# A change to a kernel

A Trainium2 kernel in raw Bass. Each change is traced through the code before it is run; then its result is given, and at the end why.

## The inputs

From the reference program:

~~~python
D_MODEL = 1024
BATCH = 1
SEQ = 256
DEPTH = 1
DEC_BATCH = 8
DEC_SEQ = 1
PAST_LEN = 1024
PAGE_SIZE = 128
N_HEADS = 8
QK_NOPE = 64
QK_ROPE = 32
QK_DIM = QK_NOPE + QK_ROPE
V_DIM = 64
Q_LORA = 384
KV_LORA = 256
ROPE_THETA = 10000.0
Q_BLOCK = 128
CONV_W = 3
CONV_DIM = 512
CHUNK = 128
GM_GROUPS = 8
GM_DIM = 512
GM_GROUP_DIM = GM_DIM // GM_GROUPS
N_EXPERTS = 64
TOP_K = 8
N_EXPERT_GROUPS = 8
TOPK_GROUPS = 4
D_EXPERT = 256
D_SHARED = 256
ROUTED_SCALE = 2.5
TOKEN_BLOCK = 128
N_BRANCH = 3
EPS = 1e-6
OFF_Q = 0
OFF_KV = OFF_Q + Q_LORA
OFF_KR = OFF_KV + KV_LORA
OFF_CB = OFF_KR + QK_ROPE
OFF_CC = OFF_CB + CONV_DIM
OFF_CH = OFF_CC + CONV_DIM
OFF_U = OFF_CH + CONV_DIM
OFF_V = OFF_U + GM_DIM
OFF_G = OFF_V + GM_DIM
IN_DIM = OFF_G + N_BRANCH * D_MODEL
kernel_name = "hybrid_mla_conv_gmlp_moe_adaln_step"
~~~

The reference program's inputs, by name, type and shape:

~~~text
x_prompt: float32 [1, 256, 1024]
x_sample: float32 [8, 1, 1024]
cache_kv_latent: float32 [1, 80, 128, 256]
cache_k_rope: float32 [1, 80, 128, 32]
state_conv: float32 [1, 8, 2, 512]
page_table: int32 [8, 8]
c_prompt: float32 [1, 1024]
c_sample: float32 [8, 1024]
w_ada: float32 [1, 1024, 6144]
b_ada: float32 [1, 6144]
g_norm_mix: float32 [1, 1024]
g_norm_ffn: float32 [1, 1024]
w_in: float32 [1, 1024, 6304]
g_q_lat: float32 [1, 384]
w_uq: float32 [1, 384, 8, 96]
g_kv_lat: float32 [1, 256]
w_uk: float32 [1, 256, 8, 64]
w_uv: float32 [1, 256, 8, 64]
g_qk_q: float32 [1, 96]
g_qk_k: float32 [1, 96]
w_br_a: float32 [1, 512, 1024]
w_conv: float32 [1, 3, 512]
w_br_b: float32 [1, 512, 1024]
g_v_ln: float32 [1, 512]
w_spatial: float32 [1, 8, 128, 128]
b_spatial: float32 [1, 8, 128]
w_br_c: float32 [1, 512, 1024]
w_out: float32 [1, 1024, 1024]
w_router: float32 [1, 1024, 64]
b_router: float32 [1, 64]
w_e_gate: float32 [1, 64, 1024, 256]
w_e_up: float32 [1, 64, 1024, 256]
w_e_down: float32 [1, 64, 256, 1024]
w_sh_gate: float32 [1, 1024, 256]
w_sh_up: float32 [1, 1024, 256]
w_sh_down: float32 [1, 256, 1024]
~~~

## The kernel

This version passes the check below. Parts that the changes do not touch are left out, as marked.

~~~python
from contextlib import ExitStack
import numpy as np
import concourse.bass as bass
from concourse import mybir
ALU = mybir.AluOpType
ACT = mybir.ActivationFunctionType
AX = mybir.AxisListType
F32 = mybir.dt.float32
I32 = mybir.dt.int32
RMAX = bass.bass_isa.ReduceOp.max
P = 128
D = 1024
DT = D // P
NP_ = 256
NS = 8
NT = NP_ + NS
NC = 1 + NS
H = 8
NOPE, ROPE = 64, 32
QK = NOPE + ROPE
QL, KL = 384, 256
QT, KT_ = QL // P, KL // P
CW = 512
CT = CW // P
NPG = 8
NPOOL = 80
E = 64
# ... lines 28 to 33 left out
SLOT = 8 * 768
NSLOT = 4
V_BADA, V_GMIX, V_GFFN, V_GQ, V_GKV, V_GV, V_CONV, V_W00, V_GQQ, V_GQK = 0, 48, 56, 64, 67, 69, 73, 85, 89, 90
NVEC = 91
T_Q, T_KV, T_CB, T_CC, T_CH, T_U, T_V = 0, 3, 5, 9, 13, 17, 21
NTILE = 25
# ... lines 40 to 52 stand in the diff
for _s, _c in STAGES:
    BASE[_s] = _n
    _n += _c
for _s in ("moe", "fgates", "fexp"):
    assert BASE[_s] % 4 == 0, (_s, BASE[_s])
# ... lines 58 to 70 left out
for _p in range(NPAIR):
# ... lines 72 to 76 left out
    for _m in range(4 if _p else 0):
        _use("C", _p - 1, _m)
    _use("T", _p)
    for _m in range(4 if _p else 0):
        _use("C", _p - 1, _m + 4)
for _m in range(8):
    _use("C", NPAIR - 1, _m)
assert _n == BASE["fgates"]
def turn(i, n, per):
# ... lines 86 to 96 stand in the diff
    return [n for n, _ in ITEMS[b]].index(name)
def arrival(b, name):
    return 16 * sum(d for _, d in ITEMS[b][:before(b, name) + 1])
def build(nc, A, O):
    with ExitStack() as ctx:
# ... lines 102 to 105 left out
        ring = sb("ring", [P, NSLOT, SLOT])
        xT = sb("xT", [P, DT, NT])
        hT = sb("hT", [P, DT, NT])
        sq = sb("sq", [P, DT, NT])
        pT = sb("pT", [P, NTILE, NT])
# ... lines 111 to 122 left out
        bsp = sb("bsp", [P, CT, P])
# ... lines 124 to 129 left out
        oaT = sb("oaT", [P, CT, NT])
        ptab = sb("ptab", [1, NS * NPG], I32)
# ... lines 132 to 135 left out
        olat = sb("olat", [P, KT_, H, NS])
# ... lines 137 to 141 left out
        scr = pT[:, 0:QT, :].rearrange("p t n -> p (t n)")[:, 0:512]
        qrp = pT[:, 0:QT, :].rearrange("p t n -> p (t n)")[:, 512:768].rearrange("p (q x) -> p q x", q=NS)
# ... lines 144 to 148 left out
        zp = sb("zp", [P, CT, 2 + NP_])
        zs = sb("zs", [P, CT, NS, 3])
        lg = sb("lg", [P, 3, E])
        ch = sb("ch", [P, 3, E])
# ... lines 153 to 160 left out
        kTf = kT[:].rearrange("p h t -> p (h t)")
        acts = kTf[:, 0:4 * NT].rearrange("p (a f t) -> p a f t", a=2, f=2)
# ... lines 163 to 170 left out
        sqf = sq[:].rearrange("p h t -> p (h t)")
# ... lines 172 to 179 left out
        orow = ksq[:, :, 0:KL]
        otmp = ksq[:, :, KL:KL + NG]
        xs = sqf[:, 0:2 * D].rearrange("p (a c) -> p a c", a=2)
        qTf = qT[:].rearrange("p h t -> p (h t)")
        xTs = qTf[:, 0:2 * D].rearrange("p (a k c) -> p a k c", a=2, k=DT)
        yrow = vtok[:].rearrange("p a c -> p (a c)")
        free_p = pT[:].rearrange("p t n -> p (t n)")[:, DT * NT:NTILE * NT]
# ... lines 187 to 190 left out
        actT = oaf[:, 2 * FE:3 * FE].rearrange("p (f c) -> p f c", f=FT)
        idw = oaf[:, 3 * FE:3 * FE + NT]
        gtm = ksq[:].rearrange("p a c -> p (a c)")[:, 0:3 * P].rearrange("p (j c) -> p j c", j=3)
        actg = kTf[:, 4 * NT:8 * NT].rearrange("p (a f t) -> p a f t", a=2, f=2)
# ... lines 195 to 200 stand in the diff
            n = int(np.prod(dims))
            ap = ring[:, b, at:at + n]
            if len(dims) == 2:
                return ap.rearrange("p (a b) -> p a b", a=dims[0])
            return ap.rearrange("p (a b c) -> p a b c", a=dims[0], b=dims[1])
        wuq = part(2, 0, QT, H * QK)
        wuk = part(2, QT * H * QK, KT_, H * NOPE)
        wuv = part(2, QT * H * QK + KT_ * H * NOPE, KT_, H * NOPE)
        wukT = part(3, 0, H, KL)[0:NOPE]
        wspT = part(3, H * KL, 8, P)
# ... lines 211 to 217 stand in the diff
        pC = ctx.enter_context(nc.psum_tensor("pC", [P, 512], F32))
        pD = ctx.enter_context(nc.psum_tensor("pD", [P, 512], F32))
        full = [sem(f"bank_full{i}") for i in range(4)]
        free = [sem(f"bank_free{i}") for i in range(4)]
        wgt = [sem(f"slot_filled{i}") for i in range(NSLOT)]
        used = [sem(f"slot_used{i}") for i in range(NSLOT)]
# ... lines 224 to 227 left out
        d_rows = sem("latent_rows")
# ... lines 229 to 235 left out
        s = {n: sem(n) for n in (
            "consts", "onecol", "csig", "csilu", "ada_mm", "ada", "sq1", "var1", "rs1", "h1", "in_done", "gsig",
# ... lines 238 to 240 left out
            "pv", "orow", "olat", "oa_s",
            "asc", "atr", "aout", "amx", "aexp", "anorm", "aPT", "oa", "z", "conv", "vcen", "sqv", "varv", "rsv", "vn", "vntok", "sg", "wsp",
            "merged", "x1", "sq2", "var2", "rs2", "h2", "lsig", "gates", "gatesT", "gsel", "gbc", "gbc_used",
# ... lines 244 to 255 left out
        def _(sp):
            sp.dma_start(cT[:], A["cT"]).then_inc(d_in, 16)
            sp.dma_start(vec[:], A["vec"]).then_inc(d_in, 16)
            sp.dma_start(xT[:], A["xT"]).then_inc(d_in, 16)
            sp.dma_start(ptab[:], A["ptab"]).then_inc(d_ptab, 16)
            def cols(w, c0, nc_):
                return w.rearrange("(k p) c -> p k c", p=P)[:, :, c0:c0 + nc_]
            def reuse(b, name):
                sp.wait_ge(used[b], before(b, name))
            def ada_item(x):
                b = ADA_SLOT[x]
                if x >= 4:
                    reuse(b, f"ada{x}")
                sp.dma_start(part(b, 0, DT, 512), cols(A["w_ada"], x * 512, 512)).then_inc(wgt[b], 16)
            for x in range(4):
                ada_item(x)
            reuse(0, "in0")
            sp.dma_start(part(0, 0, DT, 672), cols(A["w_in"], 0, 672)).then_inc(wgt[0], 16)
            for j, (b, name) in enumerate(((1, "cb"), (2, "cc"), (3, "ch"), (0, "u"), (1, "v"))):
                reuse(b, name)
                sp.dma_start(part(b, 0, DT, 512), cols(A["w_in"], 672 + j * 512, 512)).then_inc(wgt[b], 16)
            ada_item(4)
            reuse(2, "mla")
            sp.dma_start(wuq, A["w_uq"]).then_inc(wgt[2], 16)
            sp.dma_start(wuk, A["w_uk"]).then_inc(wgt[2], 16)
            sp.dma_start(wuv, A["w_uv"]).then_inc(wgt[2], 16)
            for x in range(5, 12):
                ada_item(x)
            reuse(3, "late")
            sp.dma_start(wukT, A["w_ukT"]).then_inc(wgt[3], 16)
            sp.dma_start(wspT, A["wspT"]).then_inc(wgt[3], 16)
            sp.wait_ge(d_ptab, 16)
            def page(x):
                return sp.value_load(ptab[0:1, bass.ds(x, 1)], min_val=0, max_val=NPOOL - 1)
            with sp.Fori(0, NS // 2) as i:
                for b in range(2):
                    sp.wait_ge(used[b], i + before(b, "pages"))
# ... lines 293 to 308 stand in the diff
                    sp.dma_start(part(2 + hf, y * CT * 512, CT, 512), A[f"w_br_{x}"].rearrange("(k p) c -> p k c", p=P)
                                 [:, :, hf * 512:(hf + 1) * 512]).then_inc(wgt[2 + hf], 16)
# ... lines 311 to 319 stand in the diff
            out_w(0)
            def expert(b, g, u, d, wd):
                gu = part(b, 0, DT, 2 * FE)
                sp.dma_start(gu[:, :, 0:FE], g.rearrange("(k p) c -> p k c", p=P)).then_inc(wgt[b], 16)
                sp.dma_start(gu[:, :, FE:2 * FE], u.rearrange("(k p) c -> p k c", p=P)).then_inc(wgt[b], 16)
                sp.dma_start(part(b, 2 * DT * FE, FT, D), d.rearrange("(k p) c -> p k c", p=P)).then_inc(wd, 16)
            def one(w, e):
# ... lines 327 to 337 stand in the diff
                reuse(b, "exp")
                routed(b, b)
            with sp.Fori(1, E // 4) as i:
                for b0 in (0, 2):
                    for b in (b0, b0 + 1):
                        sp.wait_ge(used[b], i * 2 + (before(b, "exp") - 1))
                        gu = part(b, 0, DT, 2 * FE)
                        for u, w in enumerate(("w_e_gate", "w_e_up")):
                            sp.dma_start(gu[:, :, u * FE:(u + 1) * FE], one(w, i * 4 + b)
                                         .rearrange("(k p) c -> p k c", p=P)).then_inc(wgt[b], 16)
                    for b in (b0, b0 + 1):
                        sp.wait_ge(used[b], i * 2 + before(b, "exp"))
                        sp.dma_start(part(b, 2 * DT * FE, FT, D), one("w_e_down", i * 4 + b)
                                     .rearrange("(k p) c -> p k c", p=P)).then_inc(wgd[b], 16)
            sp.wait_ge(s["flag"], 1)
            with sp.If(sp.value_load(flag[0:1, 0:1], min_val=0, max_val=1) >= 1):
                with sp.Fori(0, E // 4) as i:
                    for b in range(4):
                        sp.wait_ge(used[b], i + (before(b, "exp") + 2 * (E // 4)))
                        routed(b, i * 4 + b)
            sp.wait_ge(s["yout"], 1)
            sp.dma_start(O["yT"], hT[:]).then_inc(d_y, 16)
            sp.wait_ge(d_y, 16)
            sp.wait_ge(d_out, 16 * 4)
            sp.wait_ge(d_vout, 16 * 2)
        @block.gpsimd
        def _(pool):
            nc.gpsimd.memset(csig[:], 0.0).then_inc(s["consts"], 1)
            pool.dma_start(fold[:], A["fold"]).then_inc(d_fold, 16)
# ... lines 367 to 372 left out
            for t, n in ((ident, "ident"), (swapm, "swapm"), (cosT, "cosT"), (sinT, "sinT"), (mask, "mask"),
                         (bsp, "bsp"),
                         (brou, "brou"), (wrou, "w_router"), (fold2, "fold2")):
                pool.dma_start(t[:], A[n]).then_inc(d_late, 16)
            pool.dma_start(zs[:, :, :, 0:2], A["stateT"]).then_inc(d_late, 16)
            pool.wait_ge(d_late, 16 * 10)
            pool.wait_ge(wgt[3], arrival(3, "late"))
# ... lines 380 to 382 left out
            pool.dma_start(O["ckvT"], pT[:, T_KV:T_KV + KT_, :]).then_inc(d_out, 16)
# ... lines 384 to 386 left out
            for t, n in ((toki[:], "toki"), (tri, "tri"), (iota, "iota")):
                pool.dma_start(t, A[n]).then_inc(d_tabs, 16)
            pool.wait_ge(s["z"], 1)
            pool.dma_start(O["convP"], zp[:, :, NP_:NP_ + 2]).then_inc(d_out, 16)
            pool.dma_start(O["convS"], zs[:, :, :, 1:3]).then_inc(d_out, 16)
# ... lines 392 to 404 stand in the diff
            pool.wait_ge(s["h2tok"], 6)
            for j, m in enumerate((P, P, NS)):
                pool.dma_start(h2rows[j * P:j * P + m, :], h2tok[0:m, j, :]).then_inc(d_tok, 16)
            pool.wait_ge(s["pmax"], 1)
            nc.gpsimd.partition_all_reduce(pall[:], pmax[:], P, RMAX).then_inc(s["pall"], 1)
            pool.wait_ge(d_tok, 16 * 3)
            def gather(q, i):
# ... lines 412 to 416 left out
                nc.gpsimd.indirect_dma_start(
                    out=xs[:, q % 2, :], out_offset=None, in_=h2rows,
                    in_offset=bass.IndirectOffsetOnAxis(ap=idx[:, q % 2:q % 2 + 1], axis=0)).then_inc(d_x[q % 2], 16)
# ... lines 420 to 426 left out
        def _(pe):
            def enter(n, i=None, per=0):
                b, k = bank(n)
                if i is not None:
                    pe.wait_ge(free[b], i * (per // 4) + k)
                elif k:
                    pe.wait_ge(free[b], k)
                return bk[b]
            def through(n, b):
                pe.wait_ge(full[n % 4], n // 4 + 1)
                pe.sem_inc(used[b], 1)
            def mm(out, lhsT, rhs, start, stop):
                return nc.tensor.matmul(out, lhsT, rhs, start=start, stop=stop)
            def sumsq(stage, src, nt, kp=P):
                n = BASE[stage]
                t = enter(n)
# ... lines 443 to 445 left out
            def ada_item(x):
                b = ADA_SLOT[x]
                n = BASE["ada0"] + x if x < 4 else BASE[f"ada{x - x % 2}"] + x % 2
                t = enter(n)
                pe.wait_ge(wgt[b], arrival(b, f"ada{x}"))
                w = part(b, 0, DT, 512)
# ... lines 452 to 455 left out
                through(n, b)
# ... lines 457 to 476 left out
            sumsq("norm1", sq, DT)
            pe.wait_ge(s["h1"], 2)
            pe.wait_ge(wgt[0], arrival(0, "in0"))
            w = part(0, 0, DT, 672)
            for m in range(6):
                n = BASE["in0"] + m
                t = enter(n)
                for k in range(DT):
                    if m < 5:
                        last = mm(t[:, 0:NT], w[:, k, m * P:(m + 1) * P], hT[:, k, :], k == 0, k == DT - 1)
                    else:
                        last = mm(t[NOPE:QK, 0:NT], w[:, k, 640:672], hT[:, k, :], k == 0, k == DT - 1)
                last.then_inc(full[n % 4], 1)
            through(n, 0)
            for c, (b, name) in enumerate(((1, "cb"), (2, "cc"), (3, "ch"), (0, "u"), (1, "v"))):
                pe.wait_ge(wgt[b], arrival(b, name))
# ... lines 493 to 509 left out
            pe.wait_ge(wgt[2], arrival(2, "mla"))
# ... lines 511 to 538 left out
            def keys(q, js):
                b = q % 2
                pe.wait_ge(wgt[b], (q // 2) * (16 * NPG) + arrival(b, "pages"))
# ... lines 542 to 574 left out
            mm(t[:, 0:H * NS], ones[0:QK, :], sq[0:QK, 0, 0:H * NS], True, True).then_inc(full[n % 4], 1)
            pe.wait_ge(s["qsg"], 1)
            pe.wait_ge(wgt[3], arrival(3, "late"))
# ... lines 578 to 588 left out
            def scores(q):
                b = q % 2
                n = BASE[f"ksc{q}"]
                t = enter(n)
                pe.wait_ge(wgt[b], (q // 2) * (16 * NPG) + arrival(b, "pages"))
# ... lines 594 to 600 left out
            def scores_fold(q):
                n = BASE[f"ksc{q}"]
# ... lines 603 to 608 left out
            def a_scores(h):
# ... lines 610 to 612 left out
                mm(pB[:, P:3 * P], qT[0:QK, h, P:NP_], kT[0:QK, h, 0:NP_], True, True).then_inc(s["asc"], 1)
# ... lines 614 to 620 left out
            def a_values(h):
                o = 64 * (h % 2)
                pe.wait_ge(s["aPT"], h + 1)
                if h:
                    pe.wait_ge(s["oa"], h)
# ... lines 626 to 629 left out
            def gmlp(step_):
                n = BASE[step_]
                if step_ == "vmean":
                    t = enter(n)
                    for k in range(CT):
                        last = mm(t[:, 0:NT], ones[:], pT[:, T_V + k, :], k == 0, k == CT - 1)
                    last.then_inc(full[n % 4], 1)
                elif step_ == "vvar":
                    pe.wait_ge(s["sqv"], 1)
                    sumsq("vvar", vsq, CT)
                elif step_ == "vtr":
                    pe.wait_ge(s["vn"], 1)
                    for b in range(2):
                        n = BASE["vtr"] + b
                        t = enter(n)
                        for k in range(CT):
                            last = nc.tensor.transpose(t[:, k * P:(k + 1) * P], vn[:, k, b * P:(b + 1) * P], ident[:])
                        last.then_inc(full[n % 4], 1)
                else:
                    pe.wait_ge(s["wsp"], 1)
                    pe.wait_ge(s["vntok"], 2)
                    for c in range(CT):
                        n = BASE["spat"] + c
                        t = enter(n)
# ... lines 654 to 659 left out
                    through(n, 3)
# ... lines 661 to 663 left out
            pe.sem_inc(used[0], 1)
            for q in range(NS):
                a_scores(q)
                if q + 1 < NS:
                    scores(q + 1)
                    keys(q + 1, range(0, 4))
                    scores_fold(q + 1)
                a_transpose(q)
# ... lines 672 to 684 stand in the diff
                        q = 4 * g + o
                        last = mm([pC, pD][g][32 * o:32 * o + H, 0:KL], sp_[:, q, j, :], pgR[q][:, j, :],
# ... lines 687 to 693 stand in the diff
                t = enter(n)
                pe.wait_ge(s["orow"], 4 * g + 4)
                for k in range(KT_):
                    last = nc.tensor.transpose(t[:, k * P:(k + 1) * P], orow[:, g, k * P:(k + 1) * P], ident[:])
                last.then_inc(full[n % 4], 1)
            pe.wait_ge(s["olat"], 2)
            for c in range(CT):
                n = BASE["uvs"] + c
                t = enter(n)
                for o in range(2):
                    h = 2 * c + o
                    for k in range(KT_):
                        last = mm(t[o * 64:(o + 1) * 64, 0:NS], wuv[:, k, h * NOPE:(h + 1) * NOPE], olat[:, k, h, :],
# ... lines 707 to 734 stand in the diff
                                  src[b][:, k, :], k == 0, k == CT - 1)
                    last.then_inc(full[n % 4], 1)
                if m % 4 == 3:
                    through(n, 2 + hf)
            pe.wait_ge(s["merged"], DT)
            for m in range(DT):
                b = 2 + m // 4
                if m % 4 == 0:
                    pe.wait_ge(wgt[b], arrival(b, f"out{m // 4}"))
                n = BASE["out"] + m
                t = enter(n)
                for k in range(DT):
                    last = mm(t[:, 0:NT], part(b, 0, DT, 512)[:, k, (m % 4) * P:(m % 4 + 1) * P], mg[:, k, :],
                              k == 0, k == DT - 1)
                last.then_inc(full[n % 4], 1)
                if m % 4 == 3:
                    through(n, b)
            pe.wait_ge(s["sq2"], 1)
            sumsq("norm2", sq, DT)
            pe.wait_ge(s["h2"], 2)
            for j, m in enumerate((P, P, NS)):
                n = BASE["rout"] + j
                t = enter(n)
                for k in range(DT):
                    last = mm(t[0:m, 0:E], hT[:, k, j * P:j * P + m], wrou[:, k, :], k == 0, k == DT - 1)
                last.then_inc(full[n % 4], 1)
            for j, m in enumerate((P, P, NS)):
                for hf in range(2):
                    n = BASE["h2tr"] + 2 * j + hf
                    t = enter(n)
                    for k in range(4):
                        last = nc.tensor.transpose(t[0:m, k * P:(k + 1) * P], hT[:, 4 * hf + k, j * P:j * P + m], ident[:])
                    last.then_inc(full[n % 4], 1)
            def dense_up(b, n0, i):
                w = part(b, 0, DT, 2 * FE)
                for f in range(FT):
                    for u in range(2):
                        n = n0 + 2 * f + u
                        t = enter(n, i, 48)
                        for k in range(DT):
                            c0 = u * FE + f * P
                            last = mm(t[:, 0:NT], w[:, k, c0:c0 + P], hT[:, k, :], k == 0, k == DT - 1)
                        last.then_inc(full[n % 4], 1)
            def dense_down(b, n0, i, par):
                w = part(b, 2 * DT * FE, FT, D)
                for m in range(DT):
                    n = n0 + m
                    t = enter(n, i, 48)
# ... lines 783 to 789 left out
                pe.sem_inc(used[b], 1)
            pe.wait_ge(wgt[2], arrival(2, "shared"))
            dense_up(2, BASE["shgu"], None)
            pe.wait_ge(s["gates"], 1)
            pe.wait_ge(d_tabs, 16 * 3)
            n = BASE["pos"]
            t = enter(n)
            for j, m in enumerate((P, P, NS)):
                for i in range(j + 1):
                    kk = (P, P, NS)[i]
                    last = mm(t[0:m, j * E:(j + 1) * E], (ones if i < j else tri)[0:kk, 0:m], ch[0:kk, i, :],
# ... lines 801 to 803 left out
            dense_down(2, BASE["shdn"], None, 1)
            for n in range(BASE["pad"], BASE["pad"] + PAD):
                enter(n)
# ... lines 807 to 812 left out
            def gates_tr(q, i):
# ... lines 814 to 816 left out
                for j, m in enumerate((P, P, NS)):
# ... lines 818 to 828 left out
            def up(p, i):
# ... lines 830 to 832 left out
                for b in sl:
                    pe.wait_ge(wgt[b], turn(i, arrival(b, "exp") + 32 * (p // 2), 16))
# ... lines 835 to 846 left out
            def down(p, i):
# ... lines 848 to 851 left out
                for hf in range(2):
# ... lines 853 to 857 left out
                    last.then_inc(s[f"dn{hf}"], 1)
                pe.wait_ge(s["dn1"], turn(i, p + 1, 1))
                for b in sl:
                    pe.sem_inc(used[b], 1)
# ... lines 862 to 870 left out
            def pair(p, i=None):
# ... lines 872 to 879 left out
                for x in range(2):
                    pe.sem_inc(used[2 * (p % 2) + x], 1)
# ... lines 882 to 896 left out
            with pe.If(pe.value_load(flag[0:1, 0:1], min_val=0, max_val=1) >= 1):
# ... lines 898 to 906 left out
                with pe.Fori(0, E // 4) as i:
                    for b in range(4):
                        par = b % 2
                        n0 = BASE["fexp"] + 12 * b
                        pe.wait_ge(wgt[b], i * 32 + (arrival(b, "exp") + 32 * (E // 4)))
# ... lines 912 to 918 left out
        def _(act):
            chain = [0]
            def link(ins):
                chain[0] += 1
                ins.then_inc(c_act, 1)
                act.wait_ge(c_act, chain[0])
            def fulls(n):
                b, k = bank(n)
                act.wait_ge(full[b], k + 1)
                return bk[b]
            act.wait_ge(d_in, 16 * 3)
            act.wait_ge(s["consts"], 1)
            nc.scalar.activation(csig[:, :, 0:NC], cT[:], ACT.Sigmoid).then_inc(s["csig"], 1)
            nc.scalar.activation(sq[:], xT[:], ACT.Square).then_inc(s["sq1"], 1)
# ... lines 933 to 942 left out
            for m in range(5):
                n = BASE["in0"] + m
                t = fulls(n)
                nc.scalar.activation(pT[:, m, :], t[:, 0:NT], ACT.Copy).then_inc(free[n % 4], 1)
# ... lines 947 to 953 left out
            nc.scalar.activation(sq[:, 0:QT + KT_, :], pT[:, T_Q:T_Q + QT + KT_, :], ACT.Square).then_inc(s["sqq"], 1)
            for j in range(20):
                n = BASE["in1"] + j
                t = fulls(n)
                nc.scalar.activation(pT[:, T_CB + j, :], t[:, 0:NT], ACT.Copy).then_inc(free[n % 4], 1)
# ... lines 959 to 967 left out
            for h in range(H):
                n = BASE["q"] + h
                t = fulls(n)
# ... lines 971 to 974 left out
            for h in range(H):
                n = BASE["k"] + h
                t = fulls(n)
# ... lines 978 to 983 left out
            nc.scalar.activation(sq[0:QK, :, :], kT[0:QK, :, :], ACT.Square).then_inc(s["sqh"], 1)
            ada_rows((10, 11))
            for b in range(2):
                n = BASE["v"] + b
                t = fulls(n)
# ... lines 989 to 991 left out
            def squares(q, js):
                for j in js:
                    n = BASE[f"know{q}"] + j if q or j < 4 else BASE["know0b"] + j - 4
                    t = fulls(n)
# ... lines 996 to 1005 left out
            nc.scalar.activation(pT[0:QK, T_CC:T_CC + H, :], qT[0:QK, :, :], ACT.Square).then_inc(s["sqh"], 1)
# ... lines 1007 to 1010 left out
            def score_rows(q):
                n = BASE[f"ksc{q}"]
                t = fulls(n)
# ... lines 1014 to 1017 left out
            for q in range(NS):
# ... lines 1019 to 1029 left out
                if h:
                    act.wait_ge(s["aout"], h)
                nc.scalar.activation(aPT, pC[:, 0:3 * P], ACT.Copy).then_inc(s["aPT"], 1)
                if q + 1 < NS:
                    squares(q + 1, (4, 5, 6, 7))
# ... lines 1035 to 1047 stand in the diff
                        nc.scalar.activation(vntok[:, b, :], t[:], ACT.Copy).then_inc(s["vntok"], 1)
                        act.wait_ge(s["vntok"], b + 1)
# ... lines 1050 to 1058 stand in the diff
                    nc.scalar.activation(orow[32 * o:32 * o + H, g, :], [pC, pD][g][32 * o:32 * o + H, 0:KL], ACT.Copy
                                         ).then_inc(s["orow"], 1)
            for c in range(CT):
                n = BASE["uvs"] + c
                t = fulls(n)
# ... lines 1064 to 1078 stand in the diff
            nc.scalar.activation(rstd[:], rstd[:], ACT.Sqrt).then_inc(s["rs2"], 1)
            for j, m in enumerate((P, P, NS)):
                n = BASE["rout"] + j
                t = fulls(n)
                nc.scalar.activation(lg[0:m, j, :], t[0:m, 0:E], ACT.Sigmoid).then_inc(s["lsig"], 1)
                act.wait_ge(s["lsig"], j + 1)
                act.sem_inc(free[n % 4], 1)
            for j, m in enumerate((P, P, NS)):
                for hf in range(2):
                    n = BASE["h2tr"] + 2 * j + hf
                    t = fulls(n)
                    nc.scalar.activation(h2tok[0:m, j, hf * 512:(hf + 1) * 512], t[0:m, :], ACT.Copy
                                         ).then_inc(s["h2tok"], 1)
                    act.wait_ge(s["h2tok"], 2 * j + hf + 1)
# ... lines 1093 to 1106 left out
            silu(BASE["shgu"], 1, None, 0)
            for n in range(BASE["pad"], BASE["pad"] + PAD):
# ... lines 1109 to 1116 left out
            def tokens_e(q, i):
                for hf in range(2):
                    n = USE["X", q, hf]
                    empty(n, i, xTs[:, q % 2, 4 * hf:4 * hf + 4, :], bk[n % 4][:].rearrange("p (k c) -> p k c", k=4))
# ... lines 1121 to 1141 left out
            with act.If(act.value_load(flag[0:1, 0:1], min_val=0, max_val=1) >= 1):
                n = BASE["fgates"]
                t = fulls(n)
# ... lines 1145 to 1154 left out
        def _(dve):
            chain = [0, c_dve]
            def link(ins):
                chain[0] += 1
                ins.then_inc(chain[1], 1)
                dve.wait_ge(chain[1], chain[0])
            def fulls(n):
                b, k = bank(n)
                dve.wait_ge(full[b], k + 1)
                return bk[b]
# ... lines 1165 to 1171 left out
            def rows(ap, k):
# ... lines 1173 to 1192 left out
            def modulate(dst, j, rs, done):
# ... lines 1194 to 1200 left out
                V.tensor_tensor(dst[:, :, NP_:NT], dst[:, :, NP_:NT], ada[:, j, :, 1:NC], ALU.add).then_inc(done, 1)
# ... lines 1202 to 1235 left out
            V.tensor_copy(kT[R, :, :], rows(krT[R, 1, :], H)).then_inc(s["kfull"], 1)
# ... lines 1237 to 1246 left out
            def page_sums(q, js):
                for j in js:
                    dve.wait_ge(s["ksq"], NPG * q + j + 1)
                    V.tensor_reduce(out=kss[:, q, j, :], in_=ksq[:, j % 2, :].rearrange("p (h d) -> p h d", h=H),
                                    op=ALU.add, axis=AX.X).then_inc(s["ksq_used"], 1)
            def head_var(stage, x):
                n = BASE[stage]
                t = fulls(n)
                link(V.tensor_scalar(hinv[:, x, :], t[0:H, 0:NT], 1.0 / QK, EPS, ALU.mult, ALU.add))
# ... lines 1256 to 1258 left out
            def head_norm(stage, dst, g):
                for h in range(H):
                    n = BASE[stage] + h
                    t = fulls(n)
# ... lines 1263 to 1273 left out
            link(V.tensor_tensor(sq[0:QK, 0, 0:H * NS].rearrange("p (h s) -> p h s", h=H), qT[0:QK, :, NP_:NT],
# ... lines 1275 to 1282 left out
            t = fulls(n)
# ... lines 1284 to 1286 left out
            t = fulls(n)
# ... lines 1288 to 1293 left out
            def conv(k):
                out = pT[:, T_CC:T_CC + CT, :]
                w = [vec[:, V_CONV + j * CT + k:V_CONV + j * CT + k + 1] for j in range(3)]
                V.tensor_scalar(out[:, k, 0:NP_], zp[:, k, 0:NP_], w[0], None, ALU.mult)
                link(V.tensor_scalar(out[:, k, NP_:NT], zs[:, k, :, 0], w[0], None, ALU.mult))
                for j in (1, 2):
                    V.scalar_tensor_tensor(out=out[:, k, 0:NP_], in0=zp[:, k, j:j + NP_], scalar=w[j],
                                           in1=out[:, k, 0:NP_], op0=ALU.mult, op1=ALU.add)
                    link(V.scalar_tensor_tensor(out=out[:, k, NP_:NT], in0=zs[:, k, :, j], scalar=w[j],
                                                in1=out[:, k, NP_:NT], op0=ALU.mult, op1=ALU.add))
                link(V.tensor_tensor(pT[:, T_CB + k, :], pT[:, T_CB + k, :], out[:, k], ALU.mult))
            def rotary_squares(q):
                b = q % 2
                dve.wait_ge(wgt[b], (q // 2) * (16 * NPG) + arrival(b, "pages"))
# ... lines 1308 to 1310 left out
                link(V.tensor_reduce(out=krss[:, q, :], in_=krsq, op=ALU.add, axis=AX.X))
            rotary_squares(0)
            for q in range(NS):
# ... lines 1314 to 1316 left out
                dve.wait_ge(s["asc"], h + 1)
                link(V.tensor_tensor(am, pB[:, 0:3 * P], mask[:], ALU.add))
# ... lines 1319 to 1327 left out
                V.tensor_scalar(aP[:, 0:P], aP[:, 0:P], arc[:, 0:1], None, ALU.mult)
                V.tensor_scalar(aP[:, P:3 * P], aP[:, P:3 * P], arc[:, 1:2], None, ALU.mult).then_inc(s["anorm"], 1)
                if q + 1 < NS:
                    page_sums(q + 1, range(2, NPG))
# ... lines 1332 to 1346 stand in the diff
                    for k in range(CT):
                        last = V.scalar_tensor_tensor(out=vn[:, k, :], in0=vn[:, k, :],
                                                      scalar=vec[:, V_GV + k:V_GV + k + 1], in1=rstd[:],
# ... lines 1350 to 1356 stand in the diff
                        link(V.tensor_tensor(big[:, c, 0:NP_].rearrange("p (b t) -> p b t", b=2),
                                             t[:, 0:NP_].rearrange("p (b t) -> p b t", b=2), rows(bsp[:, c, :], 2), ALU.add))
                        dve.sem_inc(free[n % 4], 1)
                        link(V.tensor_scalar(big[:, c, NP_:NT], vn[:, c, NP_:NT], vec[:, V_W00 + c:V_W00 + c + 1],
                                             bsp[:, c, 0:1], ALU.mult, ALU.add))
                    link(V.tensor_tensor(pT[:, T_U:T_U + CT, :], pT[:, T_U:T_U + CT, :], big[:, 0:CT, :], ALU.mult))
                    dve.sem_inc(s["sg"], 1)
# ... lines 1364 to 1366 left out
            link(V.tensor_tensor(kssp, kssp, lanes(krss[:].rearrange("p q j -> p (q j)"), H), ALU.add))
            link(V.tensor_scalar(kss, kss, 1.0 / QK, EPS, ALU.mult, ALU.add))
# ... lines 1369 to 1378 left out
            for q in range(NS):
                last = V.tensor_tensor(ssc[:, q], ssc[:, q], rows(samx[:, q], NPG), ALU.subtract)
# ... lines 1381 to 1383 left out
            link(V.tensor_reduce(out=ssum, in_=sp_.rearrange("p q j h -> p q h j"), op=ALU.add, axis=AX.X))
# ... lines 1385 to 1387 left out
            link(V.tensor_tensor(stot, pB[:, 0:NG].rearrange("p (q h) -> p q h", q=NS), eself, ALU.add))
            link(V.reciprocal(stot, stot))
            for k in range(KT_):
                last = V.tensor_tensor(otmp[:, k].rearrange("p (q h) -> p q h", q=NS), eself,
                                       lanes(pT[:, T_KV + k, NP_:NT], H), ALU.mult)
            link(last)
            for g in range(2):
                n = BASE["otr"] + g
                t = fulls(n)
                for k in range(KT_):
                    ot = otmp[:, k, g * 4 * H:(g + 1) * 4 * H].rearrange("p (q h) -> p q h", q=4)
                    link(V.tensor_tensor(ot, ot, t[:, k * P:(k + 1) * P].rearrange("p (q x) -> p q x", q=4)[:, :, 0:H],
                                         ALU.add))
                    link(V.tensor_tensor(olat[:, k, :, 4 * g:4 * g + 4].rearrange("p h q -> p q h"), ot,
                                         stot[:, 4 * g:4 * g + 4], ALU.mult))
                dve.sem_inc(free[n % 4], 1)
# ... lines 1404 to 1417 stand in the diff
                                       in1=xT[:, m, 0:NP_], op0=ALU.mult, op1=ALU.add)
                link(V.tensor_tensor(sq[:, 7, 0:NS], ps[:, NP_:NT], ada[:, j, m, 1:NC], ALU.mult))
                link(V.tensor_tensor(dst[:, m, NP_:NT], sq[:, 7, 0:NS], xT[:, m, NP_:NT], ALU.add))
            for m in range(DT):
                n = BASE["out"] + m
                t = fulls(n)
# ... lines 1424 to 1426 left out
            inv_var("norm2", D, rstd[:])
            dve.sem_inc(s["var2"], 1)
            modulate(hT, 3, s["rs2"], s["h2"])
            dve.wait_ge(s["lsig"], 3)
            for j, m in enumerate((P, P, NS)):
                link(V.tensor_tensor(ch[0:m, j], lg[0:m, j], brou[0:m], ALU.add))
                for g in range(8):
                    last = V.max(top[0:m, j, g, :], ch[0:m, j, g * 8:(g + 1) * 8])
                link(last)
                link(V.tensor_tensor(gsc[0:m, j, 0:8], top[0:m, j, :, 0], top[0:m, j, :, 1], ALU.add))
# ... lines 1437 to 1443 left out
                g3 = lanes(gms[0:m, j, 0:8], 8)
                c3 = ch[0:m, j].rearrange("p (g e) -> p g e", g=8)
                m3 = cm[0:m, j].rearrange("p (g e) -> p g e", g=8)
                link(V.tensor_tensor(m3, c3, g3, ALU.add))
                link(V.max(gtop[0:m, j], cm[0:m, j]))
                link(V.match_replace(out=ch[0:m, j], in_to_replace=gtop[0:m, j], in_values=cm[0:m, j],
                                     imm_value=-3 * BIG))
                link(V.tensor_scalar(ch[0:m, j], ch[0:m, j], -3 * BIG, None, ALU.is_equal))
                link(V.tensor_tensor(lg[0:m, j], lg[0:m, j], ch[0:m, j], ALU.mult))
                link(V.tensor_reduce(out=wsum[0:m, j:j + 1], in_=lg[0:m, j], op=ALU.add, axis=AX.X))
                link(V.reciprocal(wsum[0:m, j:j + 1], wsum[0:m, j:j + 1]))
                link(V.tensor_scalar(lg[0:m, j], lg[0:m, j], wsum[0:m, j:j + 1], ROUTED, ALU.mult, ALU.mult))
            dve.sem_inc(s["gates"], 1)
            for f in range(FT):
                n = BASE["shgu"] + 2 * f + 1
                t = fulls(n)
# ... lines 1460 to 1464 left out
            n = BASE["pos"]
            t = fulls(n)
            for j, m in enumerate((P, P, NS)):
                link(V.tensor_tensor(posm[0:m, j], t[0:m, j * E:(j + 1) * E], ch[0:m, j], ALU.mult))
# ... lines 1469 to 1472 left out
            at = [0, None, c_dve]
            def step(ins):
                at[0] += 1
                ins.then_inc(c_dve, 1)
                dve.wait_ge(c_dve, at[0] if at[1] is None else at[1] + at[0])
            def build_gates(q, i):
                e = 2 * q if i is None else i * 8 + 2 * q
                for x in range(2):
                    for j, m in enumerate((P, P, NS)):
                        last = V.tensor_scalar(gtm[0:m, j, CAP * x:CAP * (x + 1)], iota[0:m, :],
                                               posm[0:m, j, bass.ds(e + x, 1)], lg[0:m, j, bass.ds(e + x, 1)],
# ... lines 1484 to 1491 left out
            def add(q, i, ms):
                for m in ms:
                    n = USE["C", q, m]
                    dve.wait_ge(full[n % 4], turn(i, n // 4 + 1, 3))
                    V.tensor_tensor(yacc[:, m, :], yacc[:, m, :], bk[n % 4][:, 0:NT], ALU.add).then_inc(free[n % 4], 1)
# ... lines 1497 to 1574 left out
def _constants():
    pos = np.concatenate([np.arange(NP_), np.full(NS, NPG * P)]).astype(np.float32)
# ... lines 1577 to 1599 left out
def kernel(**inputs):
# ... lines 1601 to 1635 left out
    A = {k: nc.dram_tensor(f"in_{k}", v.shape, mybir.dt.from_np(v.dtype), kind="ExternalInput").ap()
# ... lines 1637 to 1650 left out
~~~

## The check

Each version is built for the chip and then run in the instruction-level simulator with its race detector on. The run must end, and the outputs must be finite and agree with the reference within bounds. A version can fail by a data race, a semaphore race, a deadlock, NaN or inf, wrong values, a read of memory that it has not written, or a refusal by the build. The simulator fills memory that was never written with NaN and refuses most reads of bytes that still belong to an earlier tile. The race detector takes semaphore waits and drains, with what follows from them, as order. Queue order serves between TensorE's matmuls and transposes, except in the row-tile case below; on another engine it does not order a compute instruction's write after an earlier compute instruction's read, whatever the distance. It also counts as data races, when nothing orders them, two engines on one PSUM bank and 32-partition quadrant, reads included; two matmuls from different row tiles of one tiling mode into one bank and quadrant; and two Pool instructions in which different Q7 cores both read or both write the same 16 partitions, the cores being counted from each operand's start partition. A wait on an engine's compute instruction covers its earlier compute instructions. Most reads of SBUF or PSUM bytes last written under another tensor's name are refused, padding included.

## Change 1, to the kernel above

~~~diff
--- before.py
+++ after.py
@@ -40,13 +40,15 @@
 PAD = 3
 KNOW = []
 for _q in range(NS):
-    KNOW += ([(f"ksc{_q + 1}", 1), (f"know{_q + 1}", NPG)] if _q + 1 < NS else []) + {1: [("vmean", 1)], 3: [("vvar", 1)], 4: [("vtr", 2)], 5: [("spat", 4)]}.get(_q, [])
+    KNOW += ([(f"ksc{_q + 1}", 1), (f"know{_q + 1}", NPG)] if _q + 1 < NS else []) + {0: [("vmean", 1)], 1: [("vvar", 1)], 2: [("vtr", 2)], 3: [("spat", 4)]}.get(_q, [])
+BRANCH = []
+for _m in range(DT):
+    BRANCH += ([(f"bg{_m + 2}", 3)] if _m + 2 < DT else []) + [(f"bo{_m}", 3)]
 STAGES = [("ada0", 4), ("norm1", 1), ("in0", 6), ("in1", 20), ("cqn", 1), ("kvn", 1), ("krs", 1), ("ada4", 2),
           ("q", 8), ("ada6", 2), ("k", 8), ("ada8", 2), ("ada10", 2), ("v", 2), ("qswap", 8), ("ksum", 1),
           ("know0", NPG // 2), ("kinv", 8), ("qsum", 1), ("know0b", NPG // 2), ("qinv", 8), ("self", 1), ("qlat", 1),
           ("ksc0", 1)] + KNOW + [
-          ("otr", 2), ("uvs", 4),
-          ("br", 48), ("out", 8), ("norm2", 1), ("rout", 3), ("h2tr", 6), ("shgu", 4), ("pos", 1), ("shdn", 8), ("pad", PAD),
+          ("bg0", 3), ("bg1", 3), ("otr", 2), ("uvs", 4)] + BRANCH + [("out", 8), ("norm2", 1), ("rout", 3), ("h2tr", 6), ("shgu", 4), ("pos", 1), ("shdn", 8), ("pad", PAD),
           ("moe", 8 + 12 * (E // 2 - 3) + 11 + 9 + 8), ("fgates", 4), ("fexp", 12 * E)]
 BASE = {}
 _n = 0
@@ -86,11 +88,11 @@
     return n if i is None else i * (4 * per) + n
 PAGES = [("pages", NPG)] * 4
 ITEMS = [[(n, 1) for n in ("ada0", "in0", "u", "ada5", "ada8", "ada10")] + PAGES
-         + [("rows1", 0), ("g0", 3), ("g2", 3), ("exp", 2)],
+         + [("rows0", 0), ("g1", 3), ("g3", 3), ("exp", 2)],
          [(n, 1) for n in ("ada1", "cb", "v", "ada6", "ada9", "ada11")] + PAGES
-         + [("rows2", 2 * NPG), ("g1", 3), ("g3", 3), ("exp", 2)],
+         + [("rows1", 3 * NPG), ("g2", 3), ("exp", 2)],
          [("ada2", 1), ("cc", 1), ("mla", 3), ("br0", 3), ("out0", 1), ("shared", 3), ("exp", 2)],
-         [(n, 1) for n in ("ada3", "ch", "ada4", "ada7")] + [("late", 2), ("rows0", 0), ("br1", 3), ("out1", 1),
+         [(n, 1) for n in ("ada3", "ch", "ada4", "ada7")] + [("late", 2), ("g0", 3), ("br1", 3), ("out1", 1),
                                                            ("exp", 2)]]
 ADA_SLOT = (0, 1, 2, 3, 3, 0, 1, 3, 0, 1, 0, 1)
 def before(b, name):
@@ -195,6 +197,7 @@
         vn = pT[:, T_V:T_V + CT, :]
         vsq = pT[:, T_CH:T_CH + CT, :]
         vntok = vsq.rearrange("p k t -> p (k t)")[:, 0:2 * CW].rearrange("p (b c) -> p b c", b=2)
+        gs = [pT[:, T_CC:T_CC + 3, :], pT[:, T_CC + 3:T_CC + 6, :], sq[:, 0:3, :]]
         mg = qT
         yacc = pT[:, 0:DT, :]
         def part(b, at, *dims):
@@ -211,7 +214,8 @@
         PGW = (KT_ + 1) * P + ROPE
         pgT = [part(b, 0, NPG, PGW) for b in range(2)]
         RS = NPG * KL
-        pgR = [part((3, 0, 1)[q // 3], (q % 3) * RS, NPG, KL) for q in range(NS)]
+        pgR = [part(q // 3, (q % 3) * RS, NPG, KL) for q in range(6)]
+        pgR += [qTf[:, 0:RS].rearrange("p (j c) -> p j c", j=NPG), kTf[:, 0:RS].rearrange("p (j c) -> p j c", j=NPG)]
         bk = [ctx.enter_context(nc.psum_tensor(f"bank{i}", [P, 512], F32)) for i in range(4)]
         pA = ctx.enter_context(nc.psum_tensor("pA", [P, 512], F32))
         pB = ctx.enter_context(nc.psum_tensor("pB", [P, 512], F32))
@@ -293,16 +297,17 @@
                     for j in range(NPG):
                         sp.dma_start(pgT[b][:, j], A["poolT"][bass.ds(page(i * (2 * NPG) + (b * NPG + j)), 1)]
                                      .rearrange("o p c -> (o p) c")).then_inc(wgt[b], 16)
-            reuse(1, "rows2")
-            for x in range(2 * NPG):
-                sp.dma_start(ring[:, 1, x * KL:(x + 1) * KL], A["poolR"][bass.ds(page(6 * NPG + x), 1)]
-                             .rearrange("o r c -> (o r) c")).then_inc(wgt[1], 16)
             def gates_w(x):
-                b = x % 2
+                b = (3, 0, 1, 0)[x]
                 reuse(b, f"g{x}")
                 for y in range(3):
                     sp.dma_start(part(b, y * DT * 256, DT, 256), cols(A["w_in"], GATE0 + y * D + x * 256, 256)
                                  ).then_inc(wgt[b], 16)
+            gates_w(0)
+            reuse(1, "rows1")
+            for x in range(3 * NPG):
+                sp.dma_start(ring[:, 1, x * KL:(x + 1) * KL], A["poolR"][bass.ds(page(3 * NPG + x), 1)]
+                             .rearrange("o r c -> (o r) c")).then_inc(wgt[1], 16)
             def branch_w(hf):
                 reuse(2 + hf, f"br{hf}")
                 for y, x in enumerate("abc"):
@@ -311,9 +316,8 @@
             def out_w(hf):
                 reuse(2 + hf, f"out{hf}")
                 sp.dma_start(part(2 + hf, 0, DT, 512), cols(A["w_out"], hf * 512, 512)).then_inc(wgt[2 + hf], 16)
-            gates_w(0)
+            gates_w(1)
             branch_w(0)
-            gates_w(1)
             branch_w(1)
             gates_w(2)
             gates_w(3)
@@ -327,11 +331,11 @@
                 return A[w][bass.ds(e, 1)].rearrange("o r c -> (o r) c")
             def routed(b, e):
                 expert(b, *(A[w][e] if isinstance(e, int) else one(w, e) for w in ("w_e_gate", "w_e_up", "w_e_down")), wgd[b])
+            reuse(1, "exp")
+            routed(1, 1)
             reuse(0, "exp")
             routed(0, 0)
             out_w(1)
-            reuse(1, "exp")
-            routed(1, 1)
             reuse(2, "shared")
             expert(2, A["w_sh_gate"], A["w_sh_up"], A["w_sh_down"], wgt[2])
             for b in (3, 2):
@@ -392,13 +396,14 @@
             pool.wait_ge(s["vn"], 1)
             pool.dma_start(O["vnP"], vn[:, :, P:NP_]).then_inc(d_vout, 16)
             pool.dma_start(O["vnS"], vn[:, :, NP_:NT]).then_inc(d_vout, 16)
-            for r, b in enumerate((3, 0)):
-                pool.wait_ge(used[b], before(b, f"rows{r}"))
-                for x in range(3 * NPG):
-                    at = r * 3 * NPG + x
-                    pg = pool.value_load(ptab[0:1, at:at + 1], min_val=0, max_val=NPOOL - 1)
-                    pool.dma_start(ring[:, b, x * KL:(x + 1) * KL], A["poolR"][bass.ds(pg, 1)]
-                                   .rearrange("o r c -> (o r) c")).then_inc(d_rows, 16)
+            for at in [*range(3 * NPG), *range(6 * NPG, 8 * NPG)]:
+                if at == 0:
+                    pool.wait_ge(used[0], before(0, "rows0"))
+                if at == 6 * NPG:
+                    pool.wait_ge(s["asc"], H)
+                pg = pool.value_load(ptab[0:1, at:at + 1], min_val=0, max_val=NPOOL - 1)
+                pool.dma_start(pgR[at // NPG][:, at % NPG, :], A["poolR"][bass.ds(pg, 1)]
+                               .rearrange("o r c -> (o r) c")).then_inc(d_rows, 16)
             pool.wait_ge(s["smx"], 1)
             nc.gpsimd.partition_all_reduce(samx.rearrange("p q h -> p (q h)"), smx.rearrange("p q h -> p (q h)"), P, RMAX
                                            ).then_inc(s["allmx"], 1)
@@ -672,13 +677,28 @@
                 if q + 1 < NS:
                     keys(q + 1, range(4, NPG))
                 a_values(q)
-                for step_ in {1: ("vmean",), 3: ("vvar",), 4: ("vtr",), 5: ("spat",)}.get(q, ()):
+                for step_ in {0: ("vmean",), 1: ("vvar",), 2: ("vtr",), 3: ("spat",)}.get(q, ()):
                     gmlp(step_)
+            def gates(m):
+                x = m // 2
+                b = (3, 0, 1, 0)[x]
+                pe.wait_ge(wgt[b], arrival(b, f"g{x}"))
+                for y in range(3):
+                    n = BASE[f"bg{m}"] + y
+                    t = enter(n)
+                    for k in range(DT):
+                        last = mm(t[:, 0:NT], part(b, y * DT * 256, DT, 256)[:, k, (m % 2) * P:(m % 2 + 1) * P],
+                                  hT[:, k, :], k == 0, k == DT - 1)
+                    last.then_inc(full[n % 4], 1)
+                if m % 2:
+                    through(n, b)
+            gates(0)
+            gates(1)
             pe.wait_ge(s["psumd"], 1)
             mm(pB[:, 0:NS * H], ones[:], ssum.rearrange("p q h -> p (q h)"), True, True).then_inc(s["tot_mm"], 1)
             pe.wait_ge(s["oa"], H)
-            pe.wait_ge(d_rows, 16 * 6 * NPG)
-            pe.wait_ge(wgt[1], arrival(1, "rows2"))
+            pe.wait_ge(d_rows, 16 * 5 * NPG)
+            pe.wait_ge(wgt[1], arrival(1, "rows1"))
             for g in range(2):
                 for j in range(NPG):
                     for o in range(4):
@@ -687,7 +707,7 @@
                                   j == 0, j == NPG - 1)
                 last.then_inc(s["pv"], 1)
             pe.wait_ge(s["pv"], 2)
-            for b in (3, 0, 1):
+            for b in (0, 1):
                 pe.sem_inc(used[b], 1)
             for g in range(2):
                 n = BASE["otr"] + g
@@ -707,28 +727,19 @@
                                   k == 0, k == KT_ - 1)
                 last.then_inc(full[n % 4], 1)
             through(n, 2)
-            pe.wait_ge(s["oa"], H)
-            pe.wait_ge(s["oa_s"], CT)
             pe.wait_ge(s["conv"], 1)
             pe.wait_ge(s["sg"], 1)
             src = [oaT[:, :, :], pT[:, T_CB:T_CB + CT, :], pT[:, T_U:T_U + CT, :]]
             for m in range(DT):
-                gb, hf = m // 2 % 2, m // 4
-                if m % 2 == 0:
-                    pe.wait_ge(wgt[gb], arrival(gb, f"g{m // 2}"))
+                if m + 2 < DT:
+                    gates(m + 2)
+                if m == 0:
+                    pe.wait_ge(s["oa_s"], CT)
+                hf = m // 4
                 if m % 4 == 0:
                     pe.wait_ge(wgt[2 + hf], arrival(2 + hf, f"br{hf}"))
                 for b in range(3):
-                    n = BASE["br"] + 6 * m + b
-                    t = enter(n)
-                    for k in range(DT):
-                        last = mm(t[:, 0:NT], part(gb, b * DT * 256, DT, 256)[:, k, (m % 2) * P:(m % 2 + 1) * P],
-                                  hT[:, k, :], k == 0, k == DT - 1)
-                    last.then_inc(full[n % 4], 1)
-                if m % 2:
-                    through(n, gb)
-                for b in range(3):
-                    n = BASE["br"] + 6 * m + 3 + b
+                    n = BASE[f"bo{m}"] + b
                     t = enter(n)
                     for k in range(CT):
                         last = mm(t[:, 0:NT], part(2 + hf, b * CT * 512, CT, 512)[:, k, (m % 4) * P:(m % 4 + 1) * P],
@@ -1035,13 +1046,13 @@
                 act.wait_ge(s["aout"], h + 1)
                 o = 64 * (h % 2)
                 nc.scalar.activation(oaT[o:o + 64, h // 2, 0:NP_], pD[o:o + 64, 0:NP_], ACT.Copy).then_inc(s["oa"], 1)
-                if q == 2:
+                if q == 0:
                     act.wait_ge(s["vcen"], 1)
                     nc.scalar.activation(vsq, vn, ACT.Square).then_inc(s["sqv"], 1)
-                if q == 3:
+                if q == 1:
                     act.wait_ge(s["varv"], 1)
                     nc.scalar.activation(rstd[:], rstd[:], ACT.Sqrt).then_inc(s["rsv"], 1)
-                if q == 4:
+                if q == 2:
                     for b in range(2):
                         n = BASE["vtr"] + b
                         t = fulls(n)
@@ -1050,9 +1061,21 @@
                         act.sem_inc(free[n % 4], 1)
             act.wait_ge(s["kss"], 1)
             nc.scalar.activation(kss, kss, ACT.Sqrt).then_inc(s["rstds"], 1)
+            def gate_sigmoids(m):
+                for b in range(3):
+                    n = BASE[f"bg{m}"] + b
+                    t = fulls(n)
+                    if m >= 3:
+                        act.wait_ge(s["merged"], m - 2)
+                    nc.scalar.activation(gs[m % 3][:, b, :], t[:, 0:NT], ACT.Sigmoid).then_inc(s["gsig"], 1)
+                    act.wait_ge(s["gsig"], 3 * m + b + 1)
+                    act.sem_inc(free[n % 4], 1)
+            act.wait_ge(s["sg"], 1)
+            gate_sigmoids(0)
             act.wait_ge(s["ssub"], 1)
             nc.scalar.activation(sp_, ssc, ACT.Exp).then_inc(s["pexp"], 1)
             nc.scalar.activation(eself, ssub, ACT.Exp).then_inc(s["pexp"], 1)
+            gate_sigmoids(1)
             for g in range(2):
                 act.wait_ge(s["pv"], g + 1)
                 for o in range(4):
@@ -1064,15 +1087,9 @@
                 nc.scalar.activation(oaT[:, c, NP_:NT], t[:, 0:NS], ACT.Copy).then_inc(s["oa_s"], 1)
                 act.wait_ge(s["oa_s"], c + 1)
                 act.sem_inc(free[n % 4], 1)
-            for m in range(DT):
-                for b in range(3):
-                    n = BASE["br"] + 6 * m + b
-                    t = fulls(n)
-                    if m >= 2:
-                        act.wait_ge(s["merged"], m - 1)
-                    nc.scalar.activation(sq[:, 3 * (m % 2) + b, :], t[:, 0:NT], ACT.Sigmoid).then_inc(s["gsig"], 1)
-                    act.wait_ge(s["gsig"], 3 * m + b + 1)
-                    act.sem_inc(free[n % 4], 1)
+            act.wait_ge(s["olat"], 2)
+            for m in range(2, DT):
+                gate_sigmoids(m)
             act.wait_ge(s["x1"], 1)
             nc.scalar.activation(sq[:], xT[:], ACT.Square).then_inc(s["sq2"], 1)
             act.wait_ge(s["var2"], 1)
@@ -1332,15 +1349,16 @@
                 dve.wait_ge(s["anorm"], h + 1)
                 if q < CT:
                     conv(q)
-                if q == 1:
+                if q == 0:
                     n = BASE["vmean"]
                     t = fulls(n)
                     link(V.tensor_scalar(rstd[:], t[:, 0:NT], 1.0 / CW, None, ALU.mult))
                     dve.sem_inc(free[n % 4], 1)
                     link(V.tensor_tensor(vn, vn, rows(rstd[:], CT), ALU.subtract))
                     dve.sem_inc(s["vcen"], 1)
-                if q == 3:
+                if q == CT - 1:
                     dve.sem_inc(s["conv"], 1)
+                if q == 1:
                     inv_var("vvar", CW, rstd[:])
                     dve.sem_inc(s["varv"], 1)
                     dve.wait_ge(s["rsv"], 1)
@@ -1350,7 +1368,7 @@
                                                       op0=ALU.mult, op1=ALU.mult)
                     link(last)
                     dve.sem_inc(s["vn"], 1)
-                if q == 5:
+                if q == 3:
                     for c in range(CT):
                         n = BASE["spat"] + c
                         t = fulls(n)
@@ -1404,14 +1422,14 @@
                 dve.sem_inc(s["olat"], 1)
             for m in range(DT):
                 for b in range(3):
-                    n = BASE["br"] + 6 * m + 3 + b
+                    n = BASE[f"bo{m}"] + b
                     t = fulls(n)
                     dve.wait_ge(s["gsig"], 3 * m + b + 1)
-                    gs = sq[:, 3 * (m % 2):3 * (m % 2) + 3, :]
-                    link(V.tensor_tensor(gs[:, b, :], t[:, 0:NT], gs[:, b, :], ALU.mult))
+                    g = gs[m % 3]
+                    link(V.tensor_tensor(g[:, b, :], t[:, 0:NT], g[:, b, :], ALU.mult))
                     dve.sem_inc(free[n % 4], 1)
-                link(V.tensor_tensor(gs[:, 0, :], gs[:, 0, :], gs[:, 1, :], ALU.add))
-                link(V.tensor_tensor(mg[:, m, :], gs[:, 0, :], gs[:, 2, :], ALU.add))
+                link(V.tensor_tensor(g[:, 0, :], g[:, 0, :], g[:, 1, :], ALU.add))
+                link(V.tensor_tensor(mg[:, m, :], g[:, 0, :], g[:, 2, :], ALU.add))
                 dve.sem_inc(s["merged"], 1)
             def residual(dst, ps, j, m):
                 V.scalar_tensor_tensor(out=dst[:, m, 0:NP_], in0=ps[:, 0:NP_], scalar=ada[:, j, m, 0:1],
~~~

### Trace

1. Hunks in order.
 - Stage table: gmlp stages move to q=0..3. "br" 48 becomes bg0, bg1 plus BRANCH.
 - ITEMS: slot 0 gets rows0, g1, g3. Slot 1 gets rows1 (24 DMAs) and g2. Slot 3 gets g0.
 - `gs`: three gate buffers, in pT tiles 9-11, pT tiles 12-14 and sq 0-2.
 - `pgR`: q=0..5 in slots 0 and 1, q=6 in qTf, q=7 in kTf.
 - SP: gates_w, rows1 and the expert order.
 - Pool: 24+16 row DMAs on d_rows.
 - PE: gmlp steps, `gates`, pv waits, `used` releases, branch loop.
 - ACT: sqv, rsv and vtr at q=0, 1, 2; `gate_sigmoids`.
 - DVE: vmean, vvar and spat at q=0, 1, 3; branch loop.

2. Stage count. Old: otr 2 + uvs 4 + br 48 = 54. New: 3+3+2+4, plus six bg of 3 (18), plus eight bo of 3 (24), is 54. The bases from "out" on are unchanged, so the `% 4` asserts hold. BRANCH runs bg2, bo0, bg3, bo1, ..., bg7, bo5, bo6, bo7. PE issues `gates(m + 2)` and then the three bo of m, the same order.

3. Does the earlier gmlp deadlock? At q=0 PE runs keys(1, 4..7), a_values(0), then vmean. DVE has done `page_sums(q + 1, range(2, NPG))` before it waits for vmean, so ACT's squares(1, 4..7) get their ksq buffers and free banks. ACT has issued aPT(0), so a_values(0) proceeds. DVE centres vn and raises vcen, and ACT squares vn after oa(0). At q=1 PE's vvar has sqv=1. DVE's inv_var gives varv, ACT gives rsv, and DVE writes vn. At q=2 PE transposes and ACT fills vntok. At q=3 spat finds vntok=2. Each wait is met by an instruction already reachable.

4. Is vsq (pT tiles 13-16) still in use at q=0? conv(0) reads zp and zs, so z precedes the loop, and ACT waits vcen, which follows conv(0) on DVE. The z lines are left out; conv(0) in the same iteration needs their result. The q squares at tiles 9-16 were read by PE's sum before qinv, ahead of vmean on PE. The conv scratch is tiles 9-12, disjoint from 13-16.

5. Slot counts. Slot 3: g0 has index 5, so SP waits used[3]>=5, reached by spat's `through(n, 3)`. Its arrival is 16*(4+2+3)=144. `through` in gates(1) makes 6, which br1 awaits. The pv release loop drops 3 in step with that, so no extra increment remains. Slot 0: rows0 index 10, g1 11 (after pv), g3 12 (after gates(3)), exp 13 (after gates(7)). Slot 1: rows1 10, g2 11 (after pv), exp 12 (after gates(5)). The expert waits on `used` and `wgt` use `before` and `arrival` by name, so slot 1's lost item follows.

6. SP order against PE. SP: g0, rows1, g1, br0, br1, g2, g3, out0, expert 1, expert 0, out1. g1 needs pv; br0 needs uvs; br1 needs gates(1); g2 needs pv; g3 needs gates(3). PE: gates(0), gates(1), pv, otr, uvs, gates(2), bo0, gates(3), bo1, gates(4). gates(6) needs g3, released by gates(3) three groups earlier. out0 needs bo3, and PE asks for out0 only after bo7. No cycle.

7. Row pages. Pool indices 0..23 go to `pgR[0..2]` in slot 0; 48..63 go to `pgR[6..7]`. That is 40 DMAs, 640 = `16 * 5 * NPG`. SP writes pages 24..47 at x*256 in slot 1, which is `pgR[3..5]` with (q%3)*2048. 3*2048=6144 fits. qTf and kTf hold 8*264=2112 floats, and 2048 fit, on 128 partitions that the DMA writes in full under the same tensor name.

8. Can the Pool DMA overwrite live qT or kT? Pool waits `s["asc"]` >= H=8, incremented by a_scores(7), `mm(pB[:, P:3 * P], qT[0:QK, h, P:NP_], kT[0:QK, h, 0:NP_]...)`. scores(7) and scores_fold(7) are issued in iteration 6, earlier on PE, so a wait on asc=8 covers them too. The earlier DVE and ACT accesses fed PE products before that. Afterwards mg=qT is written by DVE only after bo0 is full, which follows pv. kT serves acts only in the expert phase. Whether another alias of kTf lives in the omitted lines cannot be read.

9. Does Pool's new wait stall PE? a_scores(7) needs nothing that Pool does after rows0. rows0 waits used[0]>=10, from page 6, which is finished before the loop ends. smx comes later. No cycle.

10. Gate buffers. gs[0] and gs[1] cover tiles 9-14, below T_U=17. ACT waits sg before the first sigmoid. DVE raises sg after conv(3) and after spat was read, so the conv scratch and vntok are dead. gs[2] in sq is first written after `act.wait_ge(s["olat"], 2)`, which follows pv and DVE's use of ssum and stot, as the old sq gates did. Reuse: m=3 waits merged>=1, m=7 waits merged>=5; DVE raises merged after a linked read of the same buffer. The last ACT Square into sq waits x1.

11. Bank progress after the loop. bg0 takes three banks; bg1 takes the fourth and two of bg0's. ACT frees bg0 after kss and sg, then does the exps, then frees bg1. PE passes bg1 once bg0 is freed, so psumd and pexp are not held. otr's second bank needs bg1's first, freed by ACT before it waits pv. ACT's gate m=3 waits merged 1, which needs bo0, ahead of bg3 on PE. m=4 needs bo1, ahead of bg4. The ring drains.

12. Removed waits. The second `pe.wait_ge(s["oa"], H)` repeats the one before pv. `oa_s` moves after gates(2), still before bo0 reads oaT; gates(2) reads only hT and slot 0. conv and sg stay. In DVE the local `gs` assignment is gone, so the outer list is seen; `g` is rebound by later loops only.

13. Semaphore races. Each `used` level waited for before the experts is followed by an increment only after the refill it permits. Pool's wgt[3] wait for "late" comes before g0, since g0 needs spat, and spat waits `s["wsp"]`; the wsp producer lines are left out. Every printed access is ordered. The riskiest new one is the row DMA into qT and kT, closed by `pool.wait_ge(s["asc"], H)`. The forecast is a pass, with residual doubt over omitted aliases of kT.

Verdict before the run: it passes the check (chance of passing: 80 in 100).

### Result

The version passed the check.

## Why change 1 passed

A near version deadlocked:

~~~text
DeadlockException: Deadlock detected!
simulate(): machine quiescent with 16 timeline(s) still parked — deadlock:
  core 0 I-2590: parked on SemWait { wait: SyncWait { sync_type: semaphore, id: 105, ant_name: Some("bank_free1"), wait_mode: sem_ge_imm, wait_value: Some(35), wait_reg: None }, receive_overhead_ns: 12 }
  core 0 I-4938: parked on SemWait { wait: SyncWait { sync_type: semaphore, id: 101, ant_name: Some("bank_full1"), wait_mode: sem_ge_imm, wait_value: Some(36), wait_reg: None }, receive_overhead_ns: 4 }
[cut]
~~~

From that version to this one:

~~~diff
--- before.py
+++ after.py
@@ -1369,5 +1369,5 @@
                     link(last)
                     dve.sem_inc(s["vn"], 1)
-                if q == 4:
+                if q == 3:
                     for c in range(CT):
                         n = BASE["spat"] + c
~~~

The placement of the gmlp steps could most easily have broken. PE issues `spat` in iteration 3 (`3: ("spat",)`), and DVE drains it under `if q == 3:` with `dve.sem_inc(free[n % 4], 1)`. DVE must do so before its next `page_sums`.

Summing the stage table puts `spat` at numbers 137 to 140 and `ksc5` at 141. Taking bank n % 4, use n // 4, 141 is bank 1, use 35. It therefore needs `bank_free1` at 35, the release of number 137.

The near version drained at `if q == 4:`. In DVE's iteration 4, `page_sums` for `q + 1` comes first and waits for `ksq` of sequence 5, at least 8*5+0+1 = 41. Those squares need `know5`, which PE issues after `ksc5`, and PE is stopped on the bank that DVE still holds.

The message fits: a wait for `bank_free1` at 35 (likely PE entering `ksc5`) and one for `bank_full1` at 36 (likely ACT in `score_rows(5)`). DVE's own park is in the cut part.

The deciding rule comes from the code: a bank must be drained before its consumer waits on work queued behind that bank. No chip run is shown.

The trace in hindsight. Step 3 decided it, but only in part: it placed `page_sums` ahead of the gmlp work for `vmean` at q=0 and never carried that to the banks of `spat` at q=3, where the near version stuck. Step 11 drained the ring only after the loop. The recounts hold: 54 stage numbers, arrival 144, 640 for `d_rows`, 6144 floats, `bg1` first at 171 and `otr` second at 175. Steps 4, 8 and 13 rest partly on left-out lines: the z source, further aliases of `kTf`, and the `wsp` producer. The pass settles those doubts for the simulator run.

To carry over. When a step that fills shared PSUM banks moves to another loop iteration, number its banks, find the next user of each, and check that the draining engine reaches its release before any wait that depends on that next user.
